# A change to a kernel

A Trainium2 kernel in Tile for eight cores. Each change is traced through the code before it is run; then its result is given, and at the end why.

## The inputs

From the reference program:

~~~python
D_MODEL = 1024
BATCH = 1
SEQ = 1024
DEPTH = 1
D_PLE = 256
RWKV_WIDTH = D_MODEL // 2
HEAD_SIZE = 64
N_HEADS = RWKV_WIDTH // HEAD_SIZE
POOL_WIDTH = D_MODEL - RWKV_WIDTH
POOL_WINDOWS = (2, 4, 8, 16)
N_POOL_GROUPS = len(POOL_WINDOWS)
POOL_GROUP = POOL_WIDTH // N_POOL_GROUPS
DECAY_LORA = 64
AAA_LORA = 64
GATE_LORA = 128
RWKV_SPLITS = (RWKV_WIDTH, 2 * RWKV_WIDTH, 3 * RWKV_WIDTH, 3 * RWKV_WIDTH + DECAY_LORA, 3 * RWKV_WIDTH + DECAY_LORA + AAA_LORA)
RWKV_IN = 3 * RWKV_WIDTH + DECAY_LORA + AAA_LORA + GATE_LORA
IN_WIDTH = RWKV_IN + POOL_WIDTH
D_FF = -(-8 * D_MODEL // (3 * 256)) * 256
ALPHA = (2.0 * DEPTH) ** 0.25
BETA = (8.0 * DEPTH) ** -0.25
LN_EPS = 1e-5
GN_EPS = 1e-5 * HEAD_SIZE
kernel_name = 'hybrid_rwkv7_pool_deepnorm'
~~~

The reference program's inputs, by name, type and shape, before any split over the cores:

~~~text
x: bfloat16 [1, 1024, 1024]
p: bfloat16 [1, 1, 1024, 256]
ln_in_g: bfloat16 [1024]
ln_in_b: bfloat16 [1024]
w_in: bfloat16 [1, 1024, 2304]
mu_shift: bfloat16 [1, 1792]
w0: bfloat16 [1, 512]
wl_up: bfloat16 [1, 64, 512]
a0: bfloat16 [1, 512]
al_up: bfloat16 [1, 64, 512]
gl_up: bfloat16 [1, 128, 512]
k_k: bfloat16 [1, 512]
k_a: bfloat16 [1, 512]
r_k: bfloat16 [1, 8, 64]
lnx_g: bfloat16 [1, 512]
lnx_b: bfloat16 [1, 512]
pool_w: bfloat16 [1, 4, 128, 128]
pool_scale: bfloat16 [1, 512]
w_out: bfloat16 [1, 1024, 1024]
ln1_g: bfloat16 [1, 1024]
ln1_b: bfloat16 [1, 1024]
ffn_gate: bfloat16 [1, 1024, 2816]
ffn_up: bfloat16 [1, 1024, 2816]
ffn_down: bfloat16 [1, 2816, 1024]
pl_proj: bfloat16 [1, 256, 1024]
pl_gate: bfloat16 [1, 1024, 1024]
ln2_g: bfloat16 [1, 1024]
ln2_b: bfloat16 [1, 1024]
~~~

## The kernel

This version passes the check below. Parts that the changes do not touch are left out, as marked.

~~~python
import ml_dtypes
import numpy as np
import concourse.bass as bass
from concourse import mybir
from concourse.kernels.custom_comms.mesh import tile_mesh_alltoall_device
from contextlib import ExitStack
AF = mybir.ActivationFunctionType
OP = mybir.AluOpType
BF = mybir.dt.bfloat16
F32 = mybir.dt.float32
ALL = ("core_a", "core_b", "hbm")
GROUPS = [list(range(8))]
CDEC = float(np.exp(-0.5))
ALPHA = float(2.0 ** 0.25)
LN_EPS = 1e-5
GN_EPS = 1e-5 * 64
NFF = 22
LEVELS = (2, 4, 8, 16, 32)
WIDE = ("ident", "rst", "up_s", "up_i", "cen", "ones")
HALF = ("id64", "us64", "u1", "l2", "l4", "l8", "l16", "l32")
def input_shard_spec():
    return {
# ... lines 23 to 35 left out
def _tables():
# ... lines 37 to 41 left out
    def upper(b):
        return ((s // (2 * b)) == (t // (2 * b))) & ((t // b) % 2 == 1) & ((s // b) % 2 == 0)
# ... lines 44 to 54 left out
    edge = np.zeros((8, 128, 2, 4, 16), np.float32)
    for g, w in enumerate((2, 4, 8, 16)):
        band[:, g] = ((s <= t) & (s > t - w)) / float(w) - eye
        for c in range(8):
            for o in range(16):
                pos = c * 128 + o
                cnt = min(pos + 1, w)
                for src in range(pos - cnt + 1, pos + 1):
                    if src >= c * 128:
                        edge[c, src - c * 128, 0, g, o] += 1.0 / cnt
                    else:
                        for j in range(4):
                            edge[c, 32 * j + src - (c - 1) * 128 - 112, 1, g, o] += 1.0 / cnt
                edge[c, o, 0, g, o] -= 1.0
    return tab.astype(bf), band.astype(bf), edge.reshape(8 * 128, 128).astype(bf)
def kernel(tc, ins, outs):
    nc = tc.nc
    out = outs[0]
    V, A, G, PE, SP = nc.vector, nc.scalar, nc.gpsimd, nc.tensor, nc.sync
    pid = nc.sync.partition_id()
    gpid = nc.gpsimd.partition_id()
    prev = (gpid + 7) % 8
    tab, band, edge = _tables()
    NT = tab.shape[1]
# ... lines 79 to 81 left out
    win = ins["w_in"][0]
    def cm(h, j):
        return (j // 2) * 4 + h * 2 + (j % 2)
    with ExitStack() as top:
        wp = top.enter_context(tc.sbuf_pool(name="wts", bufs=1))
        cp = top.enter_context(tc.sbuf_pool(name="cst", bufs=1))
# ... lines 88 to 90 left out
        masks = cp.tile([128, NT], BF, name="masks")
        wz = cp.tile([128, 512], BF, name="wz")
        V.memset(wz[:], 0.5)
        def warm(n, t):
            for _ in range(n):
                PE.matmul(t, lhsT=wz[:, 0:128], rhs=wz[:], start=True, stop=True)
        def mk(n):
            if n in WIDE:
                o = WIDE.index(n) * 128
                return masks[:, o:o + 128]
            o = len(WIDE) * 128 + HALF.index(n) * 64
            return masks[:, o:o + 64]
        ident = mk("ident")
        A.preload_act_table_set("natural_log_exp_and_others")
        xo = f1.tile([128, 1024], BF, name="xo")
        SP.dma_start(out=xo[:, 0:512], in_=ins["x"][0, :, 0:512])
        A.dma_start(out=xo[:, 512:1024], in_=ins["x"][0, :, 512:1024])
        vrA = f1.tile([18, 128], BF, name="vrA")
        A.dma_start(out=vrA[0:8, :], in_=ins["ln_in_g"].rearrange("(k p) -> k p", p=128))
        A.dma_start(out=vrA[8:16, :], in_=ins["ln_in_b"].rearrange("(k p) -> k p", p=128))
        G.dma_start(out=masks[:, 0:256], in_=tab_d[:, 0:256])
        G.dma_start(out=masks[:, 256:NT], in_=tab_d[:, 256:NT])
        wsl = f1.tile([128, 8, 448], BF, name="wsl")
# ... lines 114 to 118 left out
        mub = f1.tile([128, 2, 64], BF, name="mub")
        for i_, o_ in ((0, 512), (1, 0)):
            SP.dma_start(out=mub[:, i_, :], in_=ins["mu_shift"][0:1, bass.ds(pid * 64 + o_, 64)].to_broadcast([128, 64]))
        wsh = f1.tile([128, 2, 8, 64], BF, name="wsh")
        vrB = f1.tile([10, 128], BF, name="vrB")
        vrC = fa.tile([20, 128], BF, name="vrC")
        def dup(r, n):
            return vrB[r:r + n, :].rearrange("j (h c) -> j h c", h=2)
        A.dma_start(out=vrA[16:18, :], in_=ins["mu_shift"][0, 1536:1792].rearrange("(j c) -> j c", j=2))
        for r, nm in ((2, "w0"), (3, "a0"), (4, "k_k")):
            G.dma_start(out=dup(r, 1), in_=ins[nm][0:1, :].unsqueeze(1).to_broadcast([1, 2, 64]))
        G.dma_start(out=dup(5, 1), in_=ins["k_a"][0:1, :].unsqueeze(1).to_broadcast([1, 2, 64]))
        G.dma_start(out=dup(6, 1), in_=ins["r_k"][0, 0:1, :].unsqueeze(1).to_broadcast([1, 2, 64]))
# ... lines 132 to 137 left out
        wal = cp.tile([128, 64], BF, name="wal")
        A.dma_start(out=wal[0:64, :], in_=ins["wl_up"][0])
        A.dma_start(out=wal[64:128, :], in_=ins["al_up"][0])
        glt = cp.tile([128, 64], BF, name="glt")
        lgx = cp.tile([128, 64], BF, name="lgx")
        lbx = cp.tile([128, 64], BF, name="lbx")
        bandt = cp.tile([128, 4, 128], BF, name="bandt")
        edget = cp.tile([128, 2, 4, 16], BF, name="edget")
        vecA = cp.tile([128, 18], F32, name="vecA")
        derl = cp.tile([128, 2], F32, name="derl")
        vec = cp.tile([128, 30], F32, name="vec")
        der = cp.tile([128, 16], F32, name="der")
        ybT = cp.tile([128, 4, 128], BF, name="ybT")
        ycat = cp.tile([128, 8, 64], BF, name="ycat")
        ysend = cp.tile([128, 8, 64], BF, name="ysend")
        pin = cp.tile([128, 256], BF, name="pin")
        plp = cp.tile([128, 2, 1024], BF, name="plp")
        hTo = cp.tile([128, 8, 130], BF, name="hTo")
        G.memset(hTo[:, :, 0:2], 0.0)
        hTa = cp.tile([128, 8, 128], BF, name="hTa")
        zs = cp.tile([128, 3, 2, 256], BF, name="zs")
        lgg = cp.tile([128, 8, 64], BF, name="lgg")
        bvg = cp.tile([128, 8, 64], BF, name="bvg")
        epsg = cp.tile([128, 1], F32, name="epsg")
        V.memset(epsg[:], GN_EPS)
        epsl = cp.tile([128, 1], F32, name="epsl")
        V.memset(epsl[:], LN_EPS)
        ln15 = cp.tile([128, 1], F32, name="ln15")
        V.memset(ln15[:], 15.0 * float(np.log(2.0)))
        rst = fa.tile([128, 4, 128], BF, name="rst")
        G.tensor_copy(out=rst[:], in_=mk("rst").unsqueeze(1).to_broadcast([128, 4, 128]))
        def ln_stats(halves, pool, tagp):
            st = pool.tile([128, 2, 6], F32, name=tagp + "st")
            mv = pool.tile([128, 2], F32, name=tagp + "mv")
            rs = pool.tile([128, 1], F32, name=tagp + "rs")
            nb = pool.tile([128, 1], F32, name=tagp + "nb")
            for q in range(2):
                V.bn_stats(out=st[:, q, :], in_=halves[q])
            V.bn_aggr(out=mv[:], in_=st[:])
            A.activation(rs[:], mv[:, 1:2], AF.Ln, bias=epsl[:])
            A.activation(rs[:], rs[:], AF.Exp, scale=-0.5)
            V.scalar_tensor_tensor(out=nb[:], in0=mv[:, 0:1], scalar=-1.0, in1=rs[:], op0=OP.mult, op1=OP.mult)
            return rs, nb
        def transpose_affine(src, dst, vv, gi, bi, fine=False, o=0):
            tps = [bank([128, 4, 128], BF, "tps") for _ in range(2)]
            for k in (0, 1, 4, 5, 2, 3, 6, 7) if fine else range(8):
                PE.transpose(tps[k % 2][:, k // 2, :], src[:, k * 128:(k + 1) * 128], ident)
            for k in (0, 1, 4, 5, 2, 3, 6, 7) if fine else range(8):
                i = tps[k % 2][:, k // 2, :]
                if k % 2 == 0:
                    V.tensor_scalar(out=dst[:, k, o:o + 128], in0=i, scalar1=vv[:, gi + k:gi + k + 1], scalar2=vv[:, bi + k:bi + k + 1], op0=OP.mult, op1=OP.add)
                else:
                    A.activation(dst[:, k, o:o + 128], i, AF.Identity, bias=vv[:, bi + k:bi + k + 1], scale=vv[:, gi + k:gi + k + 1])
        hTe = [f1.tile([128, 8, 4, 130], BF, name="hTe%d" % i) for i in range(2)]
        lsend = f1.tile([128, 2, 130], BF, name="lsend")
        lg = fa.tile([128, 8, 2, 130], BF, name="lg")
        pm = top.enter_context(tc.psum_pool(name="pm", bufs=1))
        def bank(shape, dt=F32, nm="b"):
            return pm.tile(shape, dt, name=nm, tag="ps", bufs=6)
        def bank2(shape, dt=F32, nm="c"):
            return pm.tile(shape, dt, name=nm, tag="psq", bufs=2)
        UN = {"k": (256, 8), "r": (320, 7), "v": (384, 9)}
        zp = {n: bank([128, 2, 256], F32, "z" + n) for n in UN}
        ACTE, PEE, DVEE = mybir.EngineType.Activation, mybir.EngineType.PE, mybir.EngineType.DVE
        zwarm = zp["v"][:].rearrange("p a b -> p (a b)")
        with tc.manual_schedule(engines={ACTE, PEE}):
# ... lines 204 to 209 left out
            xh = f1.tile([128, 1024], BF, name="xh")
# ... lines 211 to 217 left out
            t1l = f1.tile([128, 2, 128], F32, name="t1l")
# ... lines 219 to 229 left out
        PLE = mybir.EngineType.Pool
        top.enter_context(tc.manual_schedule(engines={PLE}))
        with tc.collective(replica_groups=GROUPS, shared_outs=[hTe[0][:], hTe[1][:], lg[:]], sems=3) as cc:
# ... lines 233 to 235 left out
            i1 = cc.remote_dma_broadcast_einops(hTe[1][:].rearrange("p r k t -> p r (k t)"), hTo[:, 4:8, :].rearrange("p k t -> p (k t)"), remote_sem=s1, repeat="R p f -> S p R f")
            cc.wait_inc(s0, i0, acquire=[hTe[0][:]])
            cc.wait_inc(s2_, i2, acquire=[lg[:]])
            cc.wait_inc(s1, i1, acquire=[hTe[1][:]])
        wout = wp.tile([128, 8, 1024], BF, name="wout", offset=0)
        gate = [wp.tile([128, 8, 1408], BF, name="gate%d" % i, offset=16384 + i * 22528) for i in range(2)]
        up = [wp.tile([128, 8, 1408], BF, name="up0", offset=16384 + 45056)]
        wu = wp.tile([128, 8, 512], BF, name="wu", offset=16384 + 67584)
        seed = hTe[1][0:1, 0, 0, 2:3]
        G.tensor_copy(out=wu[0:1, 0, 0:1], in_=seed)
        hTl = cp.tile([128, 8, 16], BF, name="hTl")
        G.tensor_copy(out=wout[0:1, 0, 0:1], in_=seed)
        G.tensor_copy(out=gate[0][0:1, 0, :].rearrange("p (q c) -> p q c", q=2)[:, :, 0], in_=hTe[1][0:1, 0, 0, 2:4])
        G.tensor_copy(out=up[0][0:1, 0, :].rearrange("p (q c) -> p q c", q=2)[:, :, 0], in_=hTe[1][0:1, 0, 0, 2:4])
        poolw = cp.tile([128, 4, 128], BF, name="poolw")
        G.tensor_copy(out=poolw[0:1, 0, 0:1], in_=seed)
        G.tensor_copy(out=glt[0:1, 0:1], in_=seed)
        G.tensor_copy(out=lgx[0:1, 0:1], in_=seed)
        G.tensor_copy(out=lbx[0:1, 0:1], in_=seed)
        G.tensor_copy(out=bandt[0:1, 0, 0:1], in_=seed)
        G.tensor_copy(out=edget[0:1, 0, 0, 0:1], in_=seed)
        G.tensor_copy(out=pin[0:1, 0:1], in_=seed)
        G.tensor_copy(out=plp[0:1, 0, 0:1], in_=seed)
        SP.dma_start(out=wu[:], in_=winv[:, :, 1792:2304])
        def halo(piece):
            V.tensor_copy(out=hTe[piece][:, 1:8, :, 1], in_=hTe[piece][:, 0:7, :, 129])
        def zmm(n, piece):
            col = UN[n][0]
            taps = 1 if n == "v" else 2
            for tap in range(taps):
                for k in range(4):
                    kk_ = piece * 4 + k
                    lt = wsl[:, kk_, col:col + 64] if tap == 0 else wsh[:, 0 if n == "k" else 1, kk_, :]
                    for q in range(2):
                        for h in range(2):
                            c0 = q * 4 + h * 2
                            PE.matmul(zp[n][64 * h:64 * h + 64, q, :], lhsT=lt, rhs=hTe[piece][:, c0:c0 + 2, k, 2 - tap:130 - tap], start=(piece == 0 and tap == 0 and k == 0 and q == 0), stop=(piece == 1 and tap == taps - 1 and k == 3 and q == 1))
        E32 = ("thw", "cs", "nrm", "csm")
        def ta(shape, dt, nm):
            if nm in ("sq", "rn", "rk"):
                return fa.tile(shape, dt, name=nm, tag="e16", bufs=2)
            if nm in E32:
                return fa.tile(shape, dt, name=nm, tag="e32", bufs=4)
            return fa.tile(shape, dt, name=nm)
# ... lines 280 to 300 left out
        aq = ta([128, 4, 2, 128], BF, "aq")
        bn = ta([128, 4, 128], BF, "bn")
# ... lines 303 to 307 left out
        def c4(t):
            return t[:].rearrange("p (a b) -> p a b", a=4)
        t1s = {}
        t2s = {}
        def shift_b(n):
            vi = UN[n][1]
            ps = zp[n]
            t1s[n] = t1 = fa.tile([128, 2, 256], F32, name="t1", tag="t1", bufs=1)
            t2s[n] = t_ = fa.tile([128, 2, 256], BF, name="t2", tag="t2", bufs=1)
            G.memset(t_[0:64, 0, 0:1], 0.0)
            A.activation(t1[:], ps[:], AF.Identity, scale=der[:, vi:vi + 1])
            A.activation(t_[:, :, 1:256], ps[:, :, 0:255], AF.Identity, scale=vec[:, vi:vi + 1])
            A.activation(t_[64:128, :, 0], ps[0:64, :, 255], AF.Identity, scale=vec[0:64, vi:vi + 1])
            A.activation(t_[0:64, 1, 0:1], ps[64:128, 0, 255:256], AF.Identity, scale=vec[64:128, vi:vi + 1])
        R2 = (slice(0, 64), slice(64, 128))
        def half(n, k):
            return mk(n).unsqueeze(1).to_broadcast([128, k, 64])
        LTd = ta([128, 8, 64], BF, "LTd")
        LTo = ta([64, 8, 64], BF, "LTo")
        U = fa.tile([128, 8, 64], BF, name="U", tag="U", bufs=2)
        M = fa.tile([128, 8, 64], BF, name="M", tag="M", bufs=2)
        bks = {}
        def bscores(jp):
            bks[jp] = bk = [bank([128, 2, 128]) for _ in range(2)]
            for m in range(2):
                for h in range(2):
                    j = jp * 2 + m
                    hs = R2[h]
                    PE.matmul(bk[h][0:64, m, 0:128], lhsT=bn[hs, j, 0:64], rhs=aq[hs, j, 0, :], start=True, stop=True)
                    PE.matmul(bk[h][64:128, m, 0:64], lhsT=bn[hs, j, 64:128], rhs=aq[hs, j, 0, 64:128], start=True, stop=True)
        def bevac(jp):
            bk = bks[jp]
            for h in range(2):
                c0 = cm(h, jp * 2)
                V.tensor_tensor(out=LTd[:, c0:c0 + 2, :], in0=bk[h][:, :, 0:64], in1=half("us64", 2), op=OP.mult)
            gs = slice(jp * 4, jp * 4 + 4)
            V.tensor_tensor(out=LTd[:, gs, :], in0=LTd[:, gs, :], in1=half("id64", 4), op=OP.add)
            V.tensor_tensor(out=U[:, gs, :], in0=LTd[:, gs, :], in1=half("u1", 4), op=OP.mult)
            ps = bank2([128, 4, 64])
            for i in range(4):
                for r in R2:
                    PE.matmul(ps[r, i, :], lhsT=U[r, jp * 4 + i, :], rhs=mk("id64")[r, :], start=True, stop=True)
            A.copy(M[:, gs, :], ps[:])
        uT = cp.tile([128, 2, 512], BF, name="uT")
        ups = {}
        def umm(ks):
            if 0 in ks:
                ups[0] = bank([128, 512], F32, "ups")
            for k in ks:
                PE.matmul(ups[0][:], lhsT=hTo[:, k, 2:130], rhs=wu[:, k, :], start=(k == 0), stop=(k == 7))
        def uhalo():
            ups[1] = bank([128, 512], F32, "uph")
            for a in range(2):
                for j in range(4):
                    PE.matmul(ups[1][32 * j:32 * j + 16, :], lhsT=hTl[:, 2 * j + a, :], rhs=wu[:, 2 * j + a, :], start=(a == 0), stop=(a == 1), tile_position=(0, 32 * j))
        G.memset(uT[:, 1, :], 0.0)
        with tc.manual_schedule(engines={ACTE, PEE, DVEE}):
            def vrows(r_, n_, o_):
                vps = bank2([128, 32], BF, "vps2")
                PE.transpose(vps[:, 0:n_], r_[:], ident[0:n_, 0:n_])
                V.tensor_copy(out=vec[:, o_:o_ + n_], in_=vps[:, 0:n_])
# ... lines 369 to 405 left out
            for i in range(2):
                G.tensor_copy(out=hTl[:, i * 4:i * 4 + 4, :], in_=hTe[i][:, bass.ds(prev, 1), :, 114:130].rearrange("p r k t -> p (r k) t"))
            G.tensor_scalar(out=sgd[:], in0=sgd[:], scalar1=0.5, scalar2=0.5, op0=OP.mult, op1=OP.add)
            A.activation(eqx[:, :, 0], cs[:, :, 63], AF.Exp, scale=CDEC)
            A.activation(ek[:], csm[:], AF.Exp, scale=CDEC)
            QS = (slice(0, 256), slice(256, 512))
# ... lines 412 to 423 left out
            for q in range(2):
# ... lines 425 to 428 left out
                V.tensor_tensor(out=bn[:, js], in0=c4(kkn)[:, js], in1=c4(ane)[:, js], op=OP.mult)
            A.copy(rz, zp["r"][:].rearrange("p a b -> p (a b)"))
            A.activation(f64[:], e64[:], AF.Exp, scale=-CDEC)
            bscores(0)
            bscores(1)
            zmm("v", 1)
            for h in range(2):
                A.copy(ff[64 * h:64 * h + 64, :].rearrange("p (q m) -> p q m", q=2), f64[:].rearrange("p (q h m) -> p q h m", q=2, h=2)[:, :, h, :])
            bevac(0)
            bevac(1)
            for jp in range(2):
                for h in range(2):
                    c0 = cm(h, jp * 2)
                    A.copy(LTo[:, c0:c0 + 2, :], bks[jp][h][0:64, :, 64:128])
        G.tensor_tensor(out=aq[:, :, 1, :], in0=rz.rearrange("p (a b) -> p a b", a=4), in1=eqx[:, :, 1:129], op=OP.mult)
        G.tensor_tensor(out=kt[:], in0=c4(k2), in1=ek[:], op=OP.mult)
        def shift_g(n):
            u = list(UN).index(n)
            G.tensor_tensor(out=zs[:, u], in0=t1s[n][:], in1=t2s[n][:], op=OP.add)
        bc = {}
        def bc_load(nm, pool, **kw):
            t = pool.tile([128, 1024], BF, name="bc_" + nm, **kw)
            SP.dma_start(out=t[:], in_=ins[nm][0].unsqueeze(0).to_broadcast([128, 1024]))
            bc[nm] = t
        gv = ins["ffn_gate"][0].rearrange("(k p) c -> p k c", p=128)
        uv = ins["ffn_up"][0].rearrange("(k p) c -> p k c", p=128)
        def w_load(wt, src, q):
            SP.dma_start(out=wt[q // 2][:, :, (q % 2) * 704:(q % 2) * 704 + 704], in_=src[:, :, q * 704:q * 704 + 704])
        SP.dma_start(out=poolw[:], in_=ins["pool_w"][0].rearrange("g c d -> c g d"))
# ... lines 458 to 469 left out
        f1s.close()
        f2 = fbs.enter_context(tc.sbuf_pool(name="frontb", bufs=1, reuse_waits="tile"))
        def t2(shape, dt, nm):
            return f2.tile(shape, dt, name=nm)
# ... lines 474 to 477 left out
        vtok = t2([128, 8, 64], BF, "vtok")
        vcen = t2([128, 8, 64], BF, "vcen")
        ktok = t2([128, 8, 64], BF, "ktok")
        btok = t2([128, 8, 64], BF, "btok")
        ga = t2([128, 8, 2, 64], BF, "ga")
# ... lines 483 to 485 left out
        kh = ta([128, 4, 128], BF, "kh")
        bh = ta([128, 4, 128], BF, "bh")
# ... lines 488 to 491 left out
        dF = fa.tile([64, 8, 64], F32, name="dF", tag="e32", bufs=4)
        G.tensor_tensor(out=dF[:], in0=ident[0:64, 0:64].unsqueeze(1).to_broadcast([64, 8, 64]), in1=f64[:].unsqueeze(2).to_broadcast([64, 8, 64]), op=OP.mult)
        def level(M, U, b, f1_, f2_, f3_, fpe):
            last = b == 32
            X = fa.tile([128, 8, 64], BF, name="X", tag="X", bufs=2)
            M2 = fa.tile([128, 8, 64], BF, name="M2", tag="M", bufs=2)
            U2 = U6 if last else fa.tile([128, 8, 64], BF, name="U2", tag="U", bufs=2)
            for g in range(2):
                gs = slice(g * 4, g * 4 + 4)
                ps = bank([128, 4, 64])
                for i in range(4):
                    for r in R2:
                        PE.matmul(ps[r, i, :], lhsT=LTd[r, g * 4 + i, :], rhs=M[r, g * 4 + i, :], start=True, stop=True)
                V.tensor_tensor(out=X[:, gs, :], in0=ps[:], in1=half("l%d" % b, 4), op=OP.mult)
            fpe()
            f1_()
            for g in range(2):
                gs = slice(g * 4, g * 4 + 4)
                ps = bank([128, 4, 64])
                for i in range(4):
                    for r in R2[:1] if last else R2:
                        PE.matmul(ps[r, i, :], lhsT=U[r, g * 4 + i, :], rhs=X[r, g * 4 + i, :], start=True, stop=True)
                if last:
                    A.copy(M2[0:64, gs, :], ps[0:64])
                else:
                    A.copy(M2[:, gs, :], ps[:])
                ps = bank([128, 4, 64])
                for i in range(4):
                    for r in R2:
                        PE.matmul(ps[r, i, :], lhsT=X[r, g * 4 + i, :], rhs=U[r, g * 4 + i, :], start=True, stop=True)
                cpy = (lambda o, i: V.tensor_copy(out=o, in_=i)) if g == 0 else A.copy
                if last:
                    for r in R2:
                        cpy(U2[r, gs, r], ps[r])
                else:
                    cpy(U2[:, gs, :], ps[:])
                if g == 0:
                    f2_()
            f3_()
            return M2, U2
        def none():
            pass
        kb = {}
        def kscores(jp, h):
            kb[jp, h] = bk = bank2([128, 2, 256])
            for m in range(2):
                j = jp * 2 + m
                PE.matmul(bk[:, m, :], lhsT=kt[R2[h], j, :], rhs=aq[R2[h], j, :, :].rearrange("p a b -> p (a b)"), start=True, stop=True)
        def amask(jp, h):
            c0 = cm(h, jp * 2)
            V.tensor_tensor(out=AkT[:, c0:c0 + 2, :], in0=kb[jp, h][:, :, 0:128], in1=up_s.to_broadcast([128, 2, 128]), op=OP.mult)
        def qmask(jp, h):
            c0 = cm(h, jp * 2)
            A.copy(QkT[:, c0:c0 + 2, :], kb[jp, h][:, :, 128:256])
            G.tensor_tensor(out=QkT[:, c0:c0 + 2, :], in0=QkT[:, c0:c0 + 2, :], in1=up_i.to_broadcast([128, 2, 128]), op=OP.mult)
        qb = {}
        def qscores(jp, h):
            qb[jp, h] = bk = bank2([128, 2, 128])
            for m in range(2):
                j = jp * 2 + m
                PE.matmul(bk[:, m, :], lhsT=bn[R2[h], j, :], rhs=aq[R2[h], j, 1, :], start=True, stop=True)
        def bmask(jp, h):
            c0 = cm(h, jp * 2)
            V.tensor_tensor(out=QbT[:, c0:c0 + 2, :], in0=qb[jp, h][:], in1=up_i.to_broadcast([128, 2, 128]), op=OP.mult)
        def totok(src, dst, cen=False):
            ps = bank([128, 4, 128], F32 if cen else BF, "tk")
            for j in range(4):
                if cen:
                    PE.matmul(ps[:, j, :], lhsT=src[:, j, :], rhs=mk("cen"), start=True, stop=True)
                else:
                    PE.transpose(ps[:, j, :], src[:, j, :], ident)
            for q in range(2):
                A.copy(dst[:, q * 4:q * 4 + 4, :].rearrange("p (h m) c -> p m h c", h=2), ps[:, 2 * q:2 * q + 2, :].rearrange("p m (h c) -> p m h c", h=2))
        vz4 = vz.rearrange("p (a b) -> p a b", a=4)
        def gatep():
            psg = bank([128, 8, 64])
            for c in range(8):
                PE.matmul(psg[:, c, :], lhsT=sgd[:, c, :], rhs=glt[:], start=True, stop=True)
            A.copy(gtok[:], psg[:])
        def bonus():
            for h in range(2):
                psb = bank([128, 8])
                for j in range(4):
                    c = cm(h, j)
                    PE.matmul(psb[:, c:c + 1], lhsT=rk[R2[h], j * 128:(j + 1) * 128], rhs=ones[R2[h], :], start=True, stop=True)
                A.copy(bon[:].rearrange("p (q h m) -> p q h m", q=2, h=2)[:, :, h], psb[:].rearrange("p (q h m) -> p q h m", q=2, h=2)[:, :, h])
        top.enter_context(tc.manual_schedule(engines={ACTE, PEE, DVEE}))
        if True:
            def vshift():
                shift_b("v")
                shift_g("v")
            M, U = level(M, U, 2, none, none, vshift, lambda: (totok(aq[:, :, 0, :], ga[:, :, 1, :]), umm((0, 1))))
            G.tensor_copy(out=bandt[:, :, 0:16], in_=edget[:, 0])
            for j in range(4):
                G.tensor_scalar(out=bh[:, j, :], in0=bn[:, j, :], scalar1=ff[:, j:j + 1], scalar2=None, op0=OP.mult)
            for j in range(4):
                G.tensor_scalar(out=kh[:, j, :], in0=kt[:, j, :], scalar1=ff[:, j:j + 1], scalar2=None, op0=OP.mult)
            G.tensor_scalar(out=rk[:], in0=rz, scalar1=vec[:, 6:7], scalar2=None, op0=OP.mult)
            G.tensor_tensor(out=rk[:], in0=rk[:], in1=k2[:], op=OP.mult)
            M, U = level(M, U, 4, none, lambda: amask(0, 0), lambda: qmask(0, 0), lambda: (kscores(0, 0), umm((2,))))
            M, U = level(M, U, 8, none, lambda: (amask(0, 1), bmask(0, 0)), lambda: (qmask(0, 1), gatep()), lambda: (kscores(0, 1), qscores(0, 0), umm((3,))))
            M, U = level(M, U, 16, none, lambda: (amask(1, 0), bmask(0, 1)), lambda: (qmask(1, 0), totok(vz4, vcen[:], True)), lambda: (kscores(1, 0), qscores(0, 1), umm((4,))))
            M, U = level(M, U, 32, none, lambda: (amask(1, 1), bmask(1, 0)), lambda: (qmask(1, 1), totok(bh[:], btok[:]), bonus()), lambda: (kscores(1, 1), qscores(1, 0), umm((5,))))
            X = fa.tile([128, 8, 64], BF, name="X6", tag="X", bufs=2)
# ... lines 596 to 601 left out
            V.tensor_copy(out=X[64:128, 0:4, :], in_=ps[64:128, 0:4, :])
            A.copy(X[64:128, 4:8, :], ps[64:128, 4:8, :])
            qscores(1, 1)
            ps = bank([128, 8, 64])
            for c in range(8):
                PE.matmul(ps[0:64, c, :], lhsT=X[64:128, c, :], rhs=U[64:128, c, 64:128], start=True, stop=True)
            umm((6, 7))
            uhalo()
            V.tensor_copy(out=ga[:, 0:4, 0, :], in_=psA[:, 0:4, :])
            A.copy(ga[:, 4:8, 0, :], psA[:, 4:8, :])
            totok(vz4, vtok[:])
            totok(kh[:], ktok[:])
            V.tensor_copy(out=U[0:64, 0:4, 64:128], in_=ps[0:64, 0:4, :])
            A.copy(U[0:64, 4:8, 64:128], ps[0:64, 4:8, :])
            bmask(1, 1)
            ua = t2([128, 8, 2, 64], BF, "ua")
            for g in range(2):
                ps = bank([128, 4, 128])
                for i in range(4):
                    c = g * 4 + i
                    PE.matmul(ps[:, i, :], lhsT=U[:, c, :], rhs=ga[:, c].rearrange("p a b -> p (a b)"), start=True, stop=True)
                (V.tensor_copy if g == 0 else A.copy)(ua[:, g * 4:g * 4 + 4].rearrange("p c a b -> p c (a b)"), ps[:])
            psp = bank([64, 8, 64])
            for c in range(8):
                PE.matmul(psp[:, c, :], lhsT=ua[:, c, 1, :], rhs=btok[:, c, :], start=True, stop=True)
            PT = t2([64, 8, 64], BF, "PT")
            V.tensor_tensor(out=PT[:], in0=psp[:], in1=dF[:], op=OP.add)
            psQ = bank([64, 8, 64])
            for c in range(7):
                PE.matmul(psQ[:, c, :], lhsT=ktok[:, c, :], rhs=vcen[:, c, :], start=(c == 0), stop=False)
                PE.matmul(psQ[:, c, :], lhsT=btok[:, c, :], rhs=ua[:, c, 0, :], start=False, stop=(c == 6))
            qst = t2([64, 8, 64], F32, "qst")
            G.tensor_scalar(out=hTa[:], in0=hTo[:, :, 2:130], scalar1=ALPHA, scalar2=None, op0=OP.mult)
            G.tensor_tensor(out=lgg[:], in0=gtok[:], in1=lgx[:].unsqueeze(1).to_broadcast([128, 8, 64]), op=OP.mult)
            A.copy(uT[:, 0, :], ups[0][:])
            for j in range(4):
                A.copy(uT[32 * j:32 * j + 16, 1, :], ups[1][32 * j:32 * j + 16, :])
            vrows(vrC, 20, 10)
            QhT = t2([64, 8, 128], BF, "QhT")
            dT = t2([128, 4, 128], BF, "dT")
            def qhat(q, eng):
                ps = bank([64, 4, 128])
                for i in range(4):
                    h, j = i // 2, q * 2 + i % 2
                    PE.matmul(ps[:, i, :], lhsT=ua[:, q * 4 + i, 1, :], rhs=QbT[:, q * 4 + i, :], start=True, stop=False)
                    PE.matmul(ps[:, i, :], lhsT=ident[:, R2[h]], rhs=aq[:, j, 1, :], start=False, stop=True)
                A.copy(QhT[:, q * 4:q * 4 + 4, :], ps[:])
            ssq = t2([128, 8], F32, "ssq")
            ysq = fa.tile([128, 8, 64], F32, name="ysq", tag="e32", bufs=4)
            yc = fa.tile([128, 8, 64], BF, name="yc", tag="e16", bufs=2)
# ... lines 652 to 654 left out
            def gn(lo, hi, pso):
                n = hi - lo
                c_ = slice(lo, hi)
                def a1():
                    if n == 1:
                        A.activation(ysq[:, lo, :], pso[:, 0, :], AF.Square, accum_out=ssq[:, lo:hi])
                    else:
                        A.activation(ysq[:, c_], pso[:], AF.Square)
                        V.tensor_reduce(out=ssq[:, c_], in_=ysq[:, c_], axis=mybir.AxisListType.X, op=OP.add)
                    A.activation(ssq[:, c_], ssq[:, c_], AF.Ln, bias=epsg[:], scale=1.0 / 64)
                    A.activation(ssq[:, c_], ssq[:, c_], AF.Exp, scale=-0.5)
                def a2():
                    if n == 1:
                        V.scalar_tensor_tensor(out=yc[:, lo, :], in0=pso[:, 0, :], scalar=ssq[:, lo:hi], in1=lgg[:, lo, :], op0=OP.mult, op1=OP.mult)
                    else:
                        V.tensor_tensor(out=yc[:, c_], in0=pso[:], in1=ssq[:, c_].unsqueeze(2).to_broadcast([128, n, 64]), op=OP.mult)
                def a3():
                    if n > 1:
                        V.tensor_tensor(out=yc[:, c_], in0=yc[:, c_], in1=lgg[:, c_], op=OP.mult)
                    V.tensor_tensor(out=ysend[:, c_], in0=yc[:, c_], in1=bvg[:, c_], op=OP.add)
                return [a1, a2, a3]
            S = f2.tile([64, 64], BF, name="S", tag="S", bufs=3)
            V.tensor_copy(out=S[:], in_=psQ[:, 0, :])
            A.copy(qst[:, 1:7], psQ[:, 1:7, :])
            qhat(0, A)
            todo = []
            psos = {}
            def opart(c):
                for lo, hi in ((0, 4), (4, 7), (7, 8)):
                    if c == lo:
                        pso = bank([128, hi - lo, 64])
                        for c_ in range(lo, hi):
                            psos[c_] = (pso, lo, hi)
                pso, lo, hi = psos[c]
                PE.matmul(pso[:, c - lo, :], lhsT=QkT[:, c, :], rhs=vcen[:, c, :], start=True, stop=False)
                PE.matmul(pso[:, c - lo, :], lhsT=QbT[:, c, :], rhs=ua[:, c, 0, :], start=False, stop=(c == 0))
            opart(0)
            opart(1)
            for c in range(1, 8):
                if c < 7:
                    psq = bank2([64, 64], F32, "psq")
                    PE.matmul(psq[:], lhsT=PT[:, c, :], rhs=S[:], start=True, stop=True)
                    Sn = f2.tile([64, 64], BF, name="S", tag="S", bufs=3)
# ... lines 698 to 700 left out
                S = Sn
# ... lines 702 to 705 left out
                if todo:
                    todo.pop(0)()
                if c == hi - 1:
                    while todo:
                        todo.pop(0)()
                    todo = gn(lo, hi, pso)
            psd = bank([128, 4, 128])
            for g in range(4):
                PE.matmul(psd[:, g, :], lhsT=uT[:, 0, g * 128:g * 128 + 128], rhs=bandt[:, g, :], start=(g == 0), stop=False)
            for g in range(4):
                PE.matmul(psd[:, g, 0:16], lhsT=uT[:, 1, g * 128:g * 128 + 128], rhs=edget[:, 1, g, :], start=False, stop=(g == 3))
            for f in todo:
                f()
            A.copy(dT[:], psd[:])
            psy = bank([128, 4, 128])
            for g in range(4):
                PE.matmul(psy[:, g, :], lhsT=poolw[:, g, :], rhs=dT[:, g, :], start=True, stop=True)
            for g in range(4):
                A.activation(ybT[:, g, :], psy[:, g, :], AF.Identity, scale=vec[:, 10 + g:11 + g])
        tile_mesh_alltoall_device(tc, ycat[:], ysend[:], replica_groups=GROUPS)
        fbs.close()
        fas.close()
        up.append(wp.tile([128, 8, 1408], BF, name="up1", offset=16384 + 67584))
        G.tensor_copy(out=gate[1][0:1, 0, :].rearrange("p (q c) -> p q c", q=2)[:, :, 0], in_=ycat[0:1, 0, 0:2])
        G.tensor_copy(out=up[1][0:1, 0, :].rearrange("p (q c) -> p q c", q=2)[:, :, 0], in_=ycat[0:1, 0, 0:2])
        with tc.sbuf_pool(name="back", bufs=1, reuse_waits="tile") as bp:
            pp = bp.tile([128, 1024], BF, name="pp")
# ... lines 733 to 738 left out
            down = bp.tile([128, NFF, 1024], BF, name="down")
            if True:
                mix = [bank([128, 512], F32, "mixp") for _ in range(2)]
                for k in range(8):
                    PE.matmul(mix[k // 4][:, (k % 4) * 128:(k % 4) * 128 + 128], lhsT=hTa[:, k, :], rhs=ident, start=(k % 4 == 0), stop=False)
                for n in range(2):
                    for k in range(4):
                        PE.matmul(mix[n][:], lhsT=ybT[:, k, :], rhs=wout[:, 4 + k, n * 512:n * 512 + 512], start=False, stop=False)
                pps = bank2([128, 2, 128], BF, "ppT")
                for k in range(2):
                    PE.transpose(pps[:, k, :], pin[:, k * 128:(k + 1) * 128], ident)
                pT = bp.tile([128, 2, 128], BF, name="pT")
                A.copy(pT[:], pps[:])
                warm(4, bank2([128, 512], F32, "wps")[:])
                yps = bank([128, 4, 128], BF, "yps")
                for k in range(4):
                    PE.transpose(yps[:, k, :], ycat[:, 2 * k:2 * k + 2, :].rearrange("p a b -> p (a b)"), ident)
                yaT = bp.tile([128, 4, 128], BF, name="yaT")
# ... lines 757 to 761 left out
                plg = wp.tile([128, 8, 1024], BF, name="plg", offset=0)
# ... lines 763 to 770 left out
                x1 = bp.tile([128, 1024], BF, name="x1", tag="x1", bufs=1)
# ... lines 772 to 774 left out
                h1T = bp.tile([128, 8, 128], BF, name="h1T")
# ... lines 776 to 784 left out
                hb = bp.tile([128, 1024], BF, name="hb")
                G.tensor_tensor(out=hb[:], in0=x1[:], in1=bc["ln1_g"][:], op=OP.mult)
                G.tensor_tensor(out=hb[:], in0=hb[:], in1=bc["ln1_b"][:], op=OP.add)
                fT = bp.tile([128, NFF, 128], BF, name="fT")
                for b in range(6):
# ... lines 790 to 797 left out
                    sl = bp.tile([128, 4, 128], BF, name="sl", tag="sl", bufs=2)
                    A.activation(sl[:, 0:nb_, :], pg[:], AF.Silu)
                    V.tensor_tensor(out=fT[:, 4 * b:4 * b + nb_, :], in0=sl[:, 0:nb_, :], in1=pu[:], op=OP.mult)
                ee = bp.tile([128, 1024], F32, name="ee", tag="ee", bufs=1)
# ... lines 802 to 813 left out
                h2 = bp.tile([128, 1024], F32, name="h2")
                st = bp.tile([128, 3, 6], F32, name="l2st")
                mv = bp.tile([128, 2], F32, name="l2mv")
                rs = bp.tile([128, 1], F32, name="l2rs")
                nb = bp.tile([128, 1], F32, name="l2nb")
# ... lines 819 to 828 left out
                xh2 = bp.tile([128, 1024], BF, name="xh2", tag="x1", bufs=1)
                ob = wp.tile([128, 2, 512], BF, name="ob", offset=16384 + 16384 + 4096)
                every = wp.tile([128, 8, 2, 512], BF, name="every", offset=16384)
# ... lines 832 to 844 left out
~~~

## The check

Each version is built for the chip and then run in the instruction-level simulator with its race detector on. The run must end, and the outputs must be finite and agree with the reference within bounds. A version can fail by a data race, a semaphore race, a deadlock, NaN or inf, wrong values, a read of memory that it has not written, or a refusal by the build. The simulator fills memory that was never written with NaN and refuses most reads of bytes that still belong to an earlier tile. Tile gives a tile its slot at its first write; tiles of one tag take their slots in the order in which the code first writes them, while other ready work may be reordered; a deadlock over slots is found when the kernel is built.

## Change 1, to the kernel above

~~~diff
--- before.py
+++ after.py
@@ -64,7 +64,7 @@
                         edge[c, src - c * 128, 0, g, o] += 1.0 / cnt
                     else:
                         for j in range(4):
-                            edge[c, 32 * j + src - (c - 1) * 128 - 112, 1, g, o] += 1.0 / cnt
+                            edge[c, 32 * j + src - (c - 1) * 128 - 96, 1, g, o] += 1.0 / cnt
                 edge[c, o, 0, g, o] -= 1.0
     return tab.astype(bf), band.astype(bf), edge.reshape(8 * 128, 128).astype(bf)
 def kernel(tc, ins, outs):
@@ -243,7 +243,7 @@
         wu = wp.tile([128, 8, 512], BF, name="wu", offset=16384 + 67584)
         seed = hTe[1][0:1, 0, 0, 2:3]
         G.tensor_copy(out=wu[0:1, 0, 0:1], in_=seed)
-        hTl = cp.tile([128, 8, 16], BF, name="hTl")
+        hTl = cp.tile([128, 8, 32], BF, name="hTl")
         G.tensor_copy(out=wout[0:1, 0, 0:1], in_=seed)
         G.tensor_copy(out=gate[0][0:1, 0, :].rearrange("p (q c) -> p q c", q=2)[:, :, 0], in_=hTe[1][0:1, 0, 0, 2:4])
         G.tensor_copy(out=up[0][0:1, 0, :].rearrange("p (q c) -> p q c", q=2)[:, :, 0], in_=hTe[1][0:1, 0, 0, 2:4])
@@ -328,19 +328,17 @@
         M = fa.tile([128, 8, 64], BF, name="M", tag="M", bufs=2)
         bks = {}
         def bscores(jp):
-            bks[jp] = bk = [bank([128, 2, 128]) for _ in range(2)]
+            bks[jp] = bk = bank([128, 2, 2, 128])
             for m in range(2):
                 for h in range(2):
                     j = jp * 2 + m
                     hs = R2[h]
-                    PE.matmul(bk[h][0:64, m, 0:128], lhsT=bn[hs, j, 0:64], rhs=aq[hs, j, 0, :], start=True, stop=True)
-                    PE.matmul(bk[h][64:128, m, 0:64], lhsT=bn[hs, j, 64:128], rhs=aq[hs, j, 0, 64:128], start=True, stop=True)
+                    PE.matmul(bk[0:64, h, m, 0:128], lhsT=bn[hs, j, 0:64], rhs=aq[hs, j, 0, :], start=True, stop=True)
+                    PE.matmul(bk[64:128, h, m, 0:64], lhsT=bn[hs, j, 64:128], rhs=aq[hs, j, 0, 64:128], start=True, stop=True)
         def bevac(jp):
-            bk = bks[jp]
-            for h in range(2):
-                c0 = cm(h, jp * 2)
-                V.tensor_tensor(out=LTd[:, c0:c0 + 2, :], in0=bk[h][:, :, 0:64], in1=half("us64", 2), op=OP.mult)
             gs = slice(jp * 4, jp * 4 + 4)
+            bk = bks[jp][:].rearrange("p h m t -> p (h m) t")
+            V.tensor_tensor(out=LTd[:, gs, :], in0=bk[:, :, 0:64], in1=half("us64", 4), op=OP.mult)
             V.tensor_tensor(out=LTd[:, gs, :], in0=LTd[:, gs, :], in1=half("id64", 4), op=OP.add)
             V.tensor_tensor(out=U[:, gs, :], in0=LTd[:, gs, :], in1=half("u1", 4), op=OP.mult)
             ps = bank2([128, 4, 64])
@@ -359,8 +357,7 @@
             ups[1] = bank([128, 512], F32, "uph")
             for a in range(2):
                 for j in range(4):
-                    PE.matmul(ups[1][32 * j:32 * j + 16, :], lhsT=hTl[:, 2 * j + a, :], rhs=wu[:, 2 * j + a, :], start=(a == 0), stop=(a == 1), tile_position=(0, 32 * j))
-        G.memset(uT[:, 1, :], 0.0)
+                    PE.matmul(ups[1][32 * j:32 * j + 32, :], lhsT=hTl[:, 2 * j + a, :], rhs=wu[:, 2 * j + a, :], start=(a == 0), stop=(a == 1), tile_position=(0, 32 * j))
         with tc.manual_schedule(engines={ACTE, PEE, DVEE}):
             def vrows(r_, n_, o_):
                 vps = bank2([128, 32], BF, "vps2")
@@ -404,7 +401,7 @@
             PE.matmul(psn[:], lhsT=mk("ones"), rhs=sq[:], start=True, stop=True)
             zmm("r", 1)
             for i in range(2):
-                G.tensor_copy(out=hTl[:, i * 4:i * 4 + 4, :], in_=hTe[i][:, bass.ds(prev, 1), :, 114:130].rearrange("p r k t -> p (r k) t"))
+                G.tensor_copy(out=hTl[:, i * 4:i * 4 + 4, :], in_=hTe[i][:, bass.ds(prev, 1), :, 98:130].rearrange("p r k t -> p (r k) t"))
             G.tensor_scalar(out=sgd[:], in0=sgd[:], scalar1=0.5, scalar2=0.5, op0=OP.mult, op1=OP.add)
             A.activation(eqx[:, :, 0], cs[:, :, 63], AF.Exp, scale=CDEC)
             A.activation(ek[:], csm[:], AF.Exp, scale=CDEC)
@@ -429,17 +426,18 @@
                 V.tensor_tensor(out=bn[:, js], in0=c4(kkn)[:, js], in1=c4(ane)[:, js], op=OP.mult)
             A.copy(rz, zp["r"][:].rearrange("p a b -> p (a b)"))
             A.activation(f64[:], e64[:], AF.Exp, scale=-CDEC)
+            umm(range(4))
             bscores(0)
+            umm((4, 5, 6))
             bscores(1)
             zmm("v", 1)
+            umm((7,))
             for h in range(2):
                 A.copy(ff[64 * h:64 * h + 64, :].rearrange("p (q m) -> p q m", q=2), f64[:].rearrange("p (q h m) -> p q h m", q=2, h=2)[:, :, h, :])
             bevac(0)
             bevac(1)
             for jp in range(2):
-                for h in range(2):
-                    c0 = cm(h, jp * 2)
-                    A.copy(LTo[:, c0:c0 + 2, :], bks[jp][h][0:64, :, 64:128])
+                A.copy(LTo[:, jp * 4:jp * 4 + 4, :], bks[jp][0:64].rearrange("p h m t -> p (h m) t")[:, :, 64:128])
         G.tensor_tensor(out=aq[:, :, 1, :], in0=rz.rearrange("p (a b) -> p a b", a=4), in1=eqx[:, :, 1:129], op=OP.mult)
         G.tensor_tensor(out=kt[:], in0=c4(k2), in1=ek[:], op=OP.mult)
         def shift_g(n):
@@ -578,9 +576,10 @@
         top.enter_context(tc.manual_schedule(engines={ACTE, PEE, DVEE}))
         if True:
             def vshift():
+                A.copy(uT[:, 0, :], ups[0][:])
                 shift_b("v")
                 shift_g("v")
-            M, U = level(M, U, 2, none, none, vshift, lambda: (totok(aq[:, :, 0, :], ga[:, :, 1, :]), umm((0, 1))))
+            M, U = level(M, U, 2, none, none, vshift, lambda: (totok(aq[:, :, 0, :], ga[:, :, 1, :])))
             G.tensor_copy(out=bandt[:, :, 0:16], in_=edget[:, 0])
             for j in range(4):
                 G.tensor_scalar(out=bh[:, j, :], in0=bn[:, j, :], scalar1=ff[:, j:j + 1], scalar2=None, op0=OP.mult)
@@ -588,10 +587,10 @@
                 G.tensor_scalar(out=kh[:, j, :], in0=kt[:, j, :], scalar1=ff[:, j:j + 1], scalar2=None, op0=OP.mult)
             G.tensor_scalar(out=rk[:], in0=rz, scalar1=vec[:, 6:7], scalar2=None, op0=OP.mult)
             G.tensor_tensor(out=rk[:], in0=rk[:], in1=k2[:], op=OP.mult)
-            M, U = level(M, U, 4, none, lambda: amask(0, 0), lambda: qmask(0, 0), lambda: (kscores(0, 0), umm((2,))))
-            M, U = level(M, U, 8, none, lambda: (amask(0, 1), bmask(0, 0)), lambda: (qmask(0, 1), gatep()), lambda: (kscores(0, 1), qscores(0, 0), umm((3,))))
-            M, U = level(M, U, 16, none, lambda: (amask(1, 0), bmask(0, 1)), lambda: (qmask(1, 0), totok(vz4, vcen[:], True)), lambda: (kscores(1, 0), qscores(0, 1), umm((4,))))
-            M, U = level(M, U, 32, none, lambda: (amask(1, 1), bmask(1, 0)), lambda: (qmask(1, 1), totok(bh[:], btok[:]), bonus()), lambda: (kscores(1, 1), qscores(1, 0), umm((5,))))
+            M, U = level(M, U, 4, none, lambda: amask(0, 0), lambda: qmask(0, 0), lambda: (kscores(0, 0)))
+            M, U = level(M, U, 8, none, lambda: (amask(0, 1), bmask(0, 0)), lambda: (qmask(0, 1), gatep()), lambda: (kscores(0, 1), qscores(0, 0)))
+            M, U = level(M, U, 16, none, lambda: (amask(1, 0), bmask(0, 1)), lambda: (qmask(1, 0), totok(vz4, vcen[:], True), totok(bh[:], btok[:])), lambda: (kscores(1, 0), qscores(0, 1)))
+            M, U = level(M, U, 32, none, lambda: (amask(1, 1), bmask(1, 0)), lambda: (qmask(1, 1), totok(kh[:], ktok[:])), lambda: (kscores(1, 1), qscores(1, 0)))
             X = fa.tile([128, 8, 64], BF, name="X6", tag="X", bufs=2)
             ps = bank([128, 8, 64])
             for c in range(8):
@@ -601,19 +600,15 @@
                 PE.matmul(psA[:, c, :], lhsT=AkT[:, c, :], rhs=vcen[:, c, :], start=True, stop=True)
             V.tensor_copy(out=X[64:128, 0:4, :], in_=ps[64:128, 0:4, :])
             A.copy(X[64:128, 4:8, :], ps[64:128, 4:8, :])
-            qscores(1, 1)
             ps = bank([128, 8, 64])
             for c in range(8):
                 PE.matmul(ps[0:64, c, :], lhsT=X[64:128, c, :], rhs=U[64:128, c, 64:128], start=True, stop=True)
-            umm((6, 7))
-            uhalo()
             V.tensor_copy(out=ga[:, 0:4, 0, :], in_=psA[:, 0:4, :])
             A.copy(ga[:, 4:8, 0, :], psA[:, 4:8, :])
-            totok(vz4, vtok[:])
-            totok(kh[:], ktok[:])
             V.tensor_copy(out=U[0:64, 0:4, 64:128], in_=ps[0:64, 0:4, :])
             A.copy(U[0:64, 4:8, 64:128], ps[0:64, 4:8, :])
-            bmask(1, 1)
+            qscores(1, 1)
+            bonus()
             ua = t2([128, 8, 2, 64], BF, "ua")
             for g in range(2):
                 ps = bank([128, 4, 128])
@@ -621,22 +616,23 @@
                     c = g * 4 + i
                     PE.matmul(ps[:, i, :], lhsT=U[:, c, :], rhs=ga[:, c].rearrange("p a b -> p (a b)"), start=True, stop=True)
                 (V.tensor_copy if g == 0 else A.copy)(ua[:, g * 4:g * 4 + 4].rearrange("p c a b -> p c (a b)"), ps[:])
-            psp = bank([64, 8, 64])
-            for c in range(8):
-                PE.matmul(psp[:, c, :], lhsT=ua[:, c, 1, :], rhs=btok[:, c, :], start=True, stop=True)
+            totok(vz4, vtok[:])
             PT = t2([64, 8, 64], BF, "PT")
-            V.tensor_tensor(out=PT[:], in0=psp[:], in1=dF[:], op=OP.add)
+            for g in range(2):
+                gs = slice(g * 4, g * 4 + 4)
+                psp = bank([64, 4, 64])
+                for c in range(g * 4, g * 4 + 4):
+                    PE.matmul(psp[:, c - g * 4, :], lhsT=ua[:, c, 1, :], rhs=btok[:, c, :], start=True, stop=True)
+                V.tensor_tensor(out=PT[:, gs], in0=psp[:], in1=dF[:, gs], op=OP.add)
             psQ = bank([64, 8, 64])
             for c in range(7):
                 PE.matmul(psQ[:, c, :], lhsT=ktok[:, c, :], rhs=vcen[:, c, :], start=(c == 0), stop=False)
                 PE.matmul(psQ[:, c, :], lhsT=btok[:, c, :], rhs=ua[:, c, 0, :], start=False, stop=(c == 6))
+            S = f2.tile([64, 64], BF, name="S", tag="S", bufs=3)
+            V.tensor_copy(out=S[:], in_=psQ[:, 0, :])
+            bmask(1, 1)
             qst = t2([64, 8, 64], F32, "qst")
-            G.tensor_scalar(out=hTa[:], in0=hTo[:, :, 2:130], scalar1=ALPHA, scalar2=None, op0=OP.mult)
             G.tensor_tensor(out=lgg[:], in0=gtok[:], in1=lgx[:].unsqueeze(1).to_broadcast([128, 8, 64]), op=OP.mult)
-            A.copy(uT[:, 0, :], ups[0][:])
-            for j in range(4):
-                A.copy(uT[32 * j:32 * j + 16, 1, :], ups[1][32 * j:32 * j + 16, :])
-            vrows(vrC, 20, 10)
             QhT = t2([64, 8, 128], BF, "QhT")
             dT = t2([128, 4, 128], BF, "dT")
             def qhat(q, eng):
@@ -652,6 +648,7 @@
             G.tensor_tensor(out=bvg[:], in0=vtok[:], in1=bon[:].unsqueeze(2).to_broadcast([128, 8, 64]), op=OP.mult)
             G.tensor_tensor(out=bvg[:], in0=bvg[:], in1=lbx[:].unsqueeze(1).to_broadcast([128, 8, 64]), op=OP.add)
             G.tensor_tensor(out=bvg[:], in0=bvg[:], in1=gtok[:], op=OP.mult)
+            G.tensor_scalar(out=hTa[:], in0=hTo[:, :, 2:130], scalar1=ALPHA, scalar2=None, op0=OP.mult)
             def gn(lo, hi, pso):
                 n = hi - lo
                 c_ = slice(lo, hi)
@@ -673,8 +670,6 @@
                         V.tensor_tensor(out=yc[:, c_], in0=yc[:, c_], in1=lgg[:, c_], op=OP.mult)
                     V.tensor_tensor(out=ysend[:, c_], in0=yc[:, c_], in1=bvg[:, c_], op=OP.add)
                 return [a1, a2, a3]
-            S = f2.tile([64, 64], BF, name="S", tag="S", bufs=3)
-            V.tensor_copy(out=S[:], in_=psQ[:, 0, :])
             A.copy(qst[:, 1:7], psQ[:, 1:7, :])
             qhat(0, A)
             todo = []
@@ -703,25 +698,42 @@
                     opart(c + 1)
                 if c == 1:
                     qhat(1, A)
+                if c == 2:
+                    uhalo()
+                    A.copy(uT[:, 1, :], ups[1][:])
+                if c == 4:
+                    vrows(vrC, 20, 10)
+                    psd = bank([128, 4, 128])
+                    for g in range(4):
+                        PE.matmul(psd[:, g, :], lhsT=uT[:, 0, g * 128:g * 128 + 128], rhs=bandt[:, g, :], start=(g == 0), stop=False)
+                    for g in range(4):
+                        PE.matmul(psd[:, g, 0:16], lhsT=uT[:, 1, g * 128:g * 128 + 128], rhs=edget[:, 1, g, :], start=False, stop=(g == 3))
+                    A.copy(dT[:], psd[:])
                 if todo:
                     todo.pop(0)()
                 if c == hi - 1:
                     while todo:
                         todo.pop(0)()
                     todo = gn(lo, hi, pso)
-            psd = bank([128, 4, 128])
-            for g in range(4):
-                PE.matmul(psd[:, g, :], lhsT=uT[:, 0, g * 128:g * 128 + 128], rhs=bandt[:, g, :], start=(g == 0), stop=False)
-            for g in range(4):
-                PE.matmul(psd[:, g, 0:16], lhsT=uT[:, 1, g * 128:g * 128 + 128], rhs=edget[:, 1, g, :], start=False, stop=(g == 3))
-            for f in todo:
-                f()
-            A.copy(dT[:], psd[:])
             psy = bank([128, 4, 128])
             for g in range(4):
                 PE.matmul(psy[:, g, :], lhsT=poolw[:, g, :], rhs=dT[:, g, :], start=True, stop=True)
+            todo[0]()
+            todo[1]()
+            todo[2]()
             for g in range(4):
                 A.activation(ybT[:, g, :], psy[:, g, :], AF.Identity, scale=vec[:, 10 + g:11 + g])
+            pps = bank2([128, 2, 128], BF, "ppT")
+            for k in range(2):
+                PE.transpose(pps[:, k, :], pin[:, k * 128:(k + 1) * 128], ident)
+            pT = cp.tile([128, 2, 128], BF, name="pT")
+            A.copy(pT[:], pps[:])
+            mix = [bank([128, 512], F32, "mixp") for _ in range(2)]
+            for k in range(8):
+                PE.matmul(mix[k // 4][:, (k % 4) * 128:(k % 4) * 128 + 128], lhsT=hTa[:, k, :], rhs=ident, start=(k % 4 == 0), stop=False)
+            for n in range(2):
+                for k in range(4):
+                    PE.matmul(mix[n][:], lhsT=ybT[:, k, :], rhs=wout[:, 4 + k, n * 512:n * 512 + 512], start=False, stop=False)
         tile_mesh_alltoall_device(tc, ycat[:], ysend[:], replica_groups=GROUPS)
         fbs.close()
         fas.close()
@@ -738,18 +750,6 @@
             bc_load("ln1_b", bp)
             down = bp.tile([128, NFF, 1024], BF, name="down")
             if True:
-                mix = [bank([128, 512], F32, "mixp") for _ in range(2)]
-                for k in range(8):
-                    PE.matmul(mix[k // 4][:, (k % 4) * 128:(k % 4) * 128 + 128], lhsT=hTa[:, k, :], rhs=ident, start=(k % 4 == 0), stop=False)
-                for n in range(2):
-                    for k in range(4):
-                        PE.matmul(mix[n][:], lhsT=ybT[:, k, :], rhs=wout[:, 4 + k, n * 512:n * 512 + 512], start=False, stop=False)
-                pps = bank2([128, 2, 128], BF, "ppT")
-                for k in range(2):
-                    PE.transpose(pps[:, k, :], pin[:, k * 128:(k + 1) * 128], ident)
-                pT = bp.tile([128, 2, 128], BF, name="pT")
-                A.copy(pT[:], pps[:])
-                warm(4, bank2([128, 512], F32, "wps")[:])
                 yps = bank([128, 4, 128], BF, "yps")
                 for k in range(4):
                     PE.transpose(yps[:, k, :], ycat[:, 2 * k:2 * k + 2, :].rearrange("p a b -> p (a b)"), ident)
~~~

### Trace

1. Inventory, in diff order.
   - `_tables`: edge row offset 112 becomes 96.
   - `hTl`: last dimension 16 becomes 32, in `cp`.
   - `bscores`/`bevac`: two `ps` banks per `jp` become one `[128, 2, 2, 128]`; masks are merged.
   - `uhalo`: 32 output rows instead of 16; the memset of `uT[:, 1, :]` goes.
   - The `hTl` copy takes `98:130`.
   - `umm` moves around `bscores`; the `LTo` copies are merged.
   - `vshift` copies `ups[0]`; level lambdas lose `umm`, `totok` of `bh` moves from level 32 to level 16, and level 32 gains `totok` of `kh`.
   - `qscores(1, 1)`, `bonus`, `totok(vz4, vtok[:])` and `bmask(1, 1)` move later; `psp` splits into two banks.
   - `S`, `hTa`, `vrows(vrC, ...)`, `uhalo` and `psd` move; the last three enter the chunk loop.
   - `pps`, `pT` (now in `cp`) and `mix` move before the all-to-all; `warm(4, ...)` goes.

2. Edge geometry. For c = 1, o = 0, w = 16, the sources run 113 to 128. Source 113 gives 113 - 0 - 96 = 17, and source 127 gives 31. The copy `98:130` holds tokens 96 to 127, because token t sits in column t + 2, so column 17 is token 113. The groups land at 32j + 17 to 32j + 31, at most 127. Rows 32j to 32j + 16 meet zero weights. Core 0 has no negative source, so its wrapped neighbour is multiplied by zero. The geometry agrees.

3. Does dropping the memset leave unwritten rows? `PE.matmul(ups[1][32 * j:32 * j + 32, :]` for j = 0 to 3 covers partitions 0 to 127, and `A.copy(uT[:, 1, :], ups[1][:])` writes every row before `psd`. Each j has its own quadrant, so the Trainium skill's PSUM page makes each `start=(a == 0)` clear only that quadrant. All four use K = 128, hence one row tile. No gap remains.

4. The new `bk`: 2 * 2 * 128 * 4 = 2048 bytes, exactly one bank. Chunk order `(h m)` gives index 2h + m within `jp * 4`, equal to `cm(h, jp * 2 + m)`. For jp = 1, h = 1, m = 0 both give 6. `bevac` reads columns 0:64 on all 128 partitions: the first matmul writes partitions 0:64 and the second 64:128. `LTo` reads 64:128 on partitions 0:64, written by the first. Contents and indices are right.

5. Do the matmuls now sharing that bank stay apart? In `bscores(0)` the order for m = 0 is:
   - h = 0: `lhsT=bn[0:64, 0, 0:64]`, output `bk[0:64, 0, 0, 0:128]`: row tile 0, column tile 0.
   - h = 0: lhsT on partitions 0:64, output `bk[64:128, 0, 0, 0:64]`: row tile 0, column tile 64.
   - h = 1: `lhsT=bn[64:128, 0, 0:64]`, output `bk[0:64, 1, 0, 0:128]`: row tile 64, column tile 0.
   - h = 1: lhsT on partitions 64:128, output `bk[64:128, 1, 0, 0:64]`: row tile 64, column tile 64.
   The first and third write the same bank and the same quadrants from different row tiles, at different columns. So do the second and fourth. Then m = 1 returns to row tile 0 in the same bank. `bscores(1)` repeats this on j = 2 and 3.

6. Is there an order between them? They sit on one TensorE queue and Tile adds no wait between two TensorE instructions that write one tile. The Trainium skill's TensorE page says matmuls on different row groups run concurrently, starting about 4 ns apart. Its PSUM page says different row tiles cannot access the same bank at the same time, leaves the synchronisation to software, and records that two such writes into one bank and quadrant raise `PSUM_COLLISION` at four or more fp32 columns. Here the widths are 128 and 64. Disjoint columns give no shelter. Queue order alone does not separate them, so the suspicion stands.

7. Does something accidental separate them? Between the first and third stands only the second, another matmul on row tile 0 with N = 64. The third uses the other half of the array rows and can start beside it; the fourth likewise against the second. No vector or scalar instruction, and no semaphore, lies inside the `m`/`h` loops. The `umm` calls stand outside `bscores`. Before the change `bk[h]` gave each h its own bank, so this overlap did not exist.

8. Other row-tile pairs. In `level`, `ps[r, i, :]` with operands on `r` puts the two row tiles in different quadrants. `kscores`, `qscores` and `bonus` take a bank per h. `qhat` contracts over 128 in both matmuls. The split `psp` contracts over 128 as well. The fault is confined to `bscores`.

9. Slots of `ps` near `umm`. `zp["v"]`, `ups[0]` and the two `bk` tiles make four of six, where the old form held `zp["v"]` and four `bk`. Through level 2, `zp["v"]` and `ups[0]` stay, leaving four; each level tile is evacuated by code that precedes the next need. `vshift` releases both afterwards, and `umm((7,))` has set `stop` before that. No cycle appears.

10. `psq` slots: `qscores(1, 1)` holds one until `bmask(1, 1)`, which comes after `S` and before the loop's `psq` tiles. `kb[1, 1]` was drained by `qmask(1, 1)` in level 32. Two slots suffice.

11. Moved producers. `totok(bh[:], ...)` and `totok(kh[:], ...)` follow the `G.tensor_scalar` loops that write `bh` and `kh`. `bonus` precedes `bvg`, as does `vtok`. `hTa` is written on gpsimd before the `mix` matmuls. `vrows(vrC, 20, 10)` at c = 4 precedes the `vec[:, 10 + g:11 + g]` reads. `PT[:, gs]` halves are both written before the loop reads `PT[:, c, :]`.

12. Loop and tail. `uhalo` at c = 2 precedes `psd` at c = 4. After c = 7, `todo` holds the three functions of `gn(7, 8, pso)`, and all three are called. `mix` holds two `ps` banks across the all-to-all, which leaves four. The loads of `pin` and `wout` are in left-out lines, so their position relative to the earlier reads stays open. `hTl` and `pT` add 256 and 512 bytes per partition; no total can be formed.

13. Weighing. The `bscores` collision is unconditional, since it follows from row groups and bank placement on every schedule, and it comes early, before any moved tail code. The unseen `pin` and `wout` loads are only a possibility. What remains uncertain is whether the check models concurrent row tiles in one bank; if it does not, the values would come out right. The forecast is a PSUM bank conflict in the merged `bk` between the h = 0 and h = 1 matmuls.

Verdict before the run: it fails with a data race (chance of passing: 24 in 100).

### Result

The version failed with a data race.

~~~text
concourse.bass_interp.WorkerRaceCondition: Worker process crashed during simulation: 1 (exit code 1), 2 (exit code 1), 3 (exit code 1), 4 (exit code 1), 5 (exit code 1), 6 (exit code 1), 7 (exit code 1), 8 (exit code 1)
Worker 1 raised bass_rust.PsumBankConflict: PSUM bank conflict (core 0): PE WRITE(b_541) and the earlier PE WRITE(b_541) both use PSUM bank 2, partitions 0-31, and nothing orders them: the earlier instruction is PE instruction #394 and engine PE is only synchronized with PE instructions through #320. PSUM collision: two Tensor Engine matmuls from different row tiles (stationary operands at SBUF partitions 0 and 64, tiling mode 64x64) write the same PSUM bank quadrant (partitions 0-63 and 0-63) without ordering. The PE array runs different row tiles of one tiling mode concurrently; on trn2 this [cut]
Prior Instruction I-542 :  PE Matmult out=[dt.float32@b_541_set:[[512, 64], [1, 128]]] in=[dt.bfloat16@aq_320_set:[[1024, 64], [1, 128]], dt.bfloat16@bn_321_set:[[512, 64], [1, 64]]] start_tensor_calc=True stop_tensor_calc=True tile_size=(64, 64) tile_position=(0, 0) ldweights=False  layer=timed_kernel
Current Instruction I-544 :  PE Matmult out=[dt.float32@b_541_set+256:[[512, 64], [1, 128]]] in=[dt.bfloat16@aq_320_set+65536:[[1024, 64], [1, 128]], dt.bfloat16@bn_321_set+32768:[[512, 64], [1, 64]]] start_tensor_calc=True stop_tensor_calc=True tile_size=(64, 64) tile_position=(64, 0) ldweights=False  layer=timed_kernel
Prior Instruction Traceback:
File "kernel.py", line 430, in kernel
bscores(0)
File "kernel.py", line 336, in bscores
PE.matmul(bk[0:64, h, m, 0:128], lhsT=bn[hs, j, 0:64], rhs=aq[hs, j, 0, :], start=True, stop=True)
~~~

## Trying a fix

Steps 5 and 6 found it: I-542 and I-544 are the m = 0 matmuls for h = 0 and h = 1, row tiles 0 and 64, writing `b_541` at bytes 0 and 256 within partitions 0-63. Each h needs its own bank; sharing it across `jp` still takes two.

~~~diff
--- before.py
+++ after.py
@@ -329,15 +329,17 @@
         bks = {}
         def bscores(jp):
-            bks[jp] = bk = bank([128, 2, 2, 128])
+            if jp == 0:
+                bks.update({h: bank([128, 2, 2, 128]) for h in range(2)})
             for m in range(2):
                 for h in range(2):
                     j = jp * 2 + m
                     hs = R2[h]
-                    PE.matmul(bk[0:64, h, m, 0:128], lhsT=bn[hs, j, 0:64], rhs=aq[hs, j, 0, :], start=True, stop=True)
-                    PE.matmul(bk[64:128, h, m, 0:64], lhsT=bn[hs, j, 64:128], rhs=aq[hs, j, 0, 64:128], start=True, stop=True)
+                    PE.matmul(bks[h][0:64, jp, m, 0:128], lhsT=bn[hs, j, 0:64], rhs=aq[hs, j, 0, :], start=True, stop=True)
+                    PE.matmul(bks[h][64:128, jp, m, 0:64], lhsT=bn[hs, j, 64:128], rhs=aq[hs, j, 0, 64:128], start=True, stop=True)
         def bevac(jp):
             gs = slice(jp * 4, jp * 4 + 4)
-            bk = bks[jp][:].rearrange("p h m t -> p (h m) t")
-            V.tensor_tensor(out=LTd[:, gs, :], in0=bk[:, :, 0:64], in1=half("us64", 4), op=OP.mult)
+            for h in range(2):
+                c0 = cm(h, jp * 2)
+                V.tensor_tensor(out=LTd[:, c0:c0 + 2, :], in0=bks[h][:, jp, :, 0:64], in1=half("us64", 2), op=OP.mult)
             V.tensor_tensor(out=LTd[:, gs, :], in0=LTd[:, gs, :], in1=half("id64", 4), op=OP.add)
             V.tensor_tensor(out=U[:, gs, :], in0=LTd[:, gs, :], in1=half("u1", 4), op=OP.mult)
@@ -437,6 +439,6 @@
             bevac(0)
             bevac(1)
-            for jp in range(2):
-                A.copy(LTo[:, jp * 4:jp * 4 + 4, :], bks[jp][0:64].rearrange("p h m t -> p (h m) t")[:, :, 64:128])
+            for h in range(2):
+                A.copy(LTo[:].rearrange("p (q h m) c -> p q h m c", q=2, h=2)[:, :, h], bks[h][0:64, :, :, 64:128])
         G.tensor_tensor(out=aq[:, :, 1, :], in0=rz.rearrange("p (a b) -> p a b", a=4), in1=eqx[:, :, 1:129], op=OP.mult)
         G.tensor_tensor(out=kt[:], in0=c4(k2), in1=ek[:], op=OP.mult)
~~~

Every write to one score bank now comes from one row tile, and both calls to `bscores` precede the first `bevac`. Each tile fills 2048 bytes, and the count stays at two score banks beside `zp["v"]` and `ups[0]`. The chunk order equals `cm`. The new risk is the four-dimensional `LTo` copy. The larger doubt is the moved tail, whose `pin` and `wout` loads are not printed and which the first fault could have hidden. Chance of passing: 80 in 100.

The patched version passed the check.

The pass confirms that one bank per `h` ends the collision and that the moved tail runs in the check; the patched version was not run on a chip. The patch cures the fault. It gives up the mask merged over `h`, and `bevac(0)` now reads banks that `bscores(1)` also writes. The first try's "bytes 0 and 256" is false: `b_541_set+256` counts float32 elements, so the second write starts at byte 1024.

## Why change 1 failed

The deciding rule is in the Trainium skill's PSUM page and in the message: matmuls of different row tiles of one tiling mode may not write one bank quadrant without synchronisation, and disjoint columns do not help. Before the change, `bk[h]` gave each row tile its own bank.

A chip would fail too: the skill page measured error 1004 at four or more columns per matmul, and these write 128 and 64.

The trace in hindsight. The forecast was right. Steps 5 to 7 decided it.

The result settles step 13's doubt: the checker does model row tiles. Step 12 left `pin` and `wout` to left-out lines; the first run stopped before the TensorE instructions that read them, and the patched version passed with those instructions where the change put them.

To carry over. When a change merges PSUM tiles into one bank, list for each matmul the start partition of its operands, its tiling mode and the quadrants it writes; two row tiles of one tiling mode writing one bank quadrant need ordering beyond the TensorE queue, even at disjoint columns.
